# A change to a kernel

A Trainium2 kernel in Tile. Each change is traced through the code before it is run; then its result is given, and at the end why.

## The inputs

From the reference program:

~~~python
D_MODEL = 1024
BATCH = 1
SEQ = 2048
DEPTH = 1
ATTN_HEADS = 8
ATTN_KV_HEADS = 2
ATTN_HEAD_DIM = 64
WINDOW = 128
DN_HEADS = 4
DN_KEY_DIM = 128
DN_VALUE_DIM = 128
CONV_WIDTH = 4
CHUNK = 64
D_FF = 4 * D_MODEL
LN_EPS = 1e-5
RMS_EPS = 1e-6
DEEPNORM_ALPHA = (2 * DEPTH) ** 0.25
DEEPNORM_BETA = (8 * DEPTH) ** -0.25
ATTN_Q_W = ATTN_HEADS * ATTN_HEAD_DIM
ATTN_KV_W = ATTN_KV_HEADS * ATTN_HEAD_DIM
DN_QK_W = DN_HEADS * DN_KEY_DIM
DN_V_W = DN_HEADS * DN_VALUE_DIM
DN_CONV_W = 2 * DN_QK_W + DN_V_W
GATE_W = 2 * D_MODEL
SPLIT_POINTS = (
    ATTN_Q_W,
    ATTN_Q_W + ATTN_KV_W,
    ATTN_Q_W + 2 * ATTN_KV_W,
    ATTN_Q_W + 2 * ATTN_KV_W + DN_CONV_W,
    ATTN_Q_W + 2 * ATTN_KV_W + DN_CONV_W + DN_V_W,
    ATTN_Q_W + 2 * ATTN_KV_W + DN_CONV_W + DN_V_W + DN_HEADS,
    ATTN_Q_W + 2 * ATTN_KV_W + DN_CONV_W + DN_V_W + 2 * DN_HEADS,
)
IN_WIDTH = ATTN_Q_W + 2 * ATTN_KV_W + DN_CONV_W + DN_V_W + 2 * DN_HEADS + GATE_W
_drawn_inputs = setup_inputs
def setup_inputs(seed: int = 0) -> dict:
    key = jax.random.key(seed)
    ks = jax.random.split(key, 16)
    f32 = jnp.float32
    x = jax.random.normal(ks[0], (BATCH, SEQ, D_MODEL), f32)
    w_in = jax.random.normal(ks[1], (DEPTH, D_MODEL, IN_WIDTH), f32) * D_MODEL ** -0.5
    conv_w = jax.random.normal(ks[2], (DEPTH, CONV_WIDTH, DN_CONV_W), f32) * CONV_WIDTH ** -0.5
    attn_sinks = jax.random.normal(ks[3], (DEPTH, ATTN_HEADS), f32) * 0.5
    dn_a_log = jnp.log(jax.random.uniform(ks[4], (DEPTH, DN_HEADS), f32, 1.0, 16.0))
    dt = jnp.exp(jax.random.uniform(ks[5], (DEPTH, DN_HEADS), f32, float(np.log(1e-3)), float(np.log(1e-1))))
    dn_dt_bias = dt + jnp.log(-jnp.expm1(-dt))
    dn_norm_w = 1.0 + 0.02 * jax.random.normal(ks[6], (DEPTH, DN_VALUE_DIM), f32)
    w_attn_out = jax.random.normal(ks[7], (DEPTH, ATTN_Q_W, D_MODEL), f32) * ATTN_Q_W ** -0.5
    w_dn_out = jax.random.normal(ks[8], (DEPTH, DN_V_W, D_MODEL), f32) * DN_V_W ** -0.5
    w_out = jax.random.normal(ks[9], (DEPTH, D_MODEL, D_MODEL), f32) * (D_MODEL ** -0.5 * DEEPNORM_BETA)
    ln1_g = 1.0 + 0.02 * jax.random.normal(ks[10], (DEPTH, D_MODEL), f32)
    ln1_b = 0.02 * jax.random.normal(ks[11], (DEPTH, D_MODEL), f32)
    w_up = jax.random.normal(ks[12], (DEPTH, D_MODEL, D_FF), f32) * D_MODEL ** -0.5
    w_down = jax.random.normal(ks[13], (DEPTH, D_FF, D_MODEL), f32) * (D_FF ** -0.5 * DEEPNORM_BETA)
    ln2_g = 1.0 + 0.02 * jax.random.normal(ks[14], (DEPTH, D_MODEL), f32)
    ln2_b = 0.02 * jax.random.normal(ks[15], (DEPTH, D_MODEL), f32)
    return {"x": x, "w_in": w_in, "conv_w": conv_w, "attn_sinks": attn_sinks,
            "dn_a_log": dn_a_log, "dn_dt_bias": dn_dt_bias, "dn_norm_w": dn_norm_w,
            "w_attn_out": w_attn_out, "w_dn_out": w_dn_out, "w_out": w_out,
            "ln1_g": ln1_g, "ln1_b": ln1_b, "w_up": w_up, "w_down": w_down,
            "ln2_g": ln2_g, "ln2_b": ln2_b}
def setup_inputs(seed=0):
    import zlib
    import numpy as np
    out = dict(_drawn_inputs(seed))
    spreads = {}
    factors = {'attn_sinks': 200.0,
     'dn_a_log': 3.529,
     'dn_norm_w': 26.677,
     'ln1_g': 2.793,
     'ln1_b': 2.695,
     'ln2_g': 23.622,
     'ln2_b': 23.582,
     'w_attn_out': 5.894}
    for name, (base, spread) in spreads.items():
        noise = np.random.default_rng([zlib.crc32(name.encode()), seed]).standard_normal(out[name].shape)
        drawn = base * np.exp(spread * noise) if base else spread * noise
        out[name] = __import__('jax').numpy.asarray(drawn.astype(out[name].dtype))
    for name, factor in factors.items():
        out[name] = (out[name] * factor).astype(out[name].dtype)
    return out
~~~

## The kernel

This version passes the check below. Parts that the changes do not touch are left out, as marked.

~~~python
from contextlib import ExitStack, nullcontext
import concourse.bass as bass
import concourse.tile as tile
from concourse import mybir
from concourse._compat import with_exitstack
from concourse.masks import make_identity
F32 = mybir.dt.float32
F32R = mybir.dt.float32r
AF = mybir.ActivationFunctionType
ALU = mybir.AluOpType
PSUM = bass.MemoryType.PSUM
DRAM = bass.MemoryType.DRAM
P = 128
T = 2048
D = 1024
NK = D // P
TQ = 512
NQ = T // TQ
DFF = 4096
ALPHA = 2.0 ** 0.25
LN_EPS = 1e-5
EPS = 1e-6
NEG = -1e30
COL_AQ, COL_AK, COL_AV = 0, 512, 640
COL_DN, COL_DZ, COL_DB = 768, 2304, 2816
COL_GA, COL_GB = 2824, 3848
def bc(ap, n):
    return ap.unsqueeze(2).to_broadcast([ap.shape[0], ap.shape[1], n])
def bc_mid(ap, n):
    return ap.unsqueeze(1).to_broadcast([ap.shape[0], n, ap.shape[1]])
def flat(ap):
    return ap.rearrange("p a b -> p (a b)")
@with_exitstack
def hybrid_layer(ctx: ExitStack, tc: tile.TileContext, x, w_in, conv_w, sinks, a_log, dt_bias, norm_w,
                 w_attn, w_dn, w_out, ln1_g, ln1_b, w_up, w_down, ln2_g, ln2_b, out):
    nc = tc.nc
    V, A, G, PE = nc.vector, nc.scalar, nc.gpsimd, nc.tensor
    x = x[0]
    out = out[0]
    w_in, w_attn, w_dn, w_out, w_up, w_down = (w[0] for w in (w_in, w_attn, w_dn, w_out, w_up, w_down))
    uid = [0]
    def new(pool, shape, tag, bufs, dt=F32):
        uid[0] += 1
        name = f"{tag}_{uid[0]}"
        n = 1
        for s_ in shape[1:]:
            n *= s_
        if n < 64 and pool in tiny:
            pool = tiny[pool]
        if pool in offchip or n % 32 == 0:
            return pool.tile(shape, dt, tag=tag, name=name, bufs=bufs)
        t = pool.tile([shape[0], -(-n // 32) * 32], dt, tag=tag, name=name, bufs=bufs)[:, 0:n]
        if len(shape) == 2:
            return t
        names = "abc"[0:len(shape) - 1]
        return t.rearrange(f"p ({' '.join(names)}) -> p {' '.join(names)}", **dict(zip(names, shape[1:])))
    offchip = []
    tiny = {}
    dram = ctx.enter_context(tc.tile_pool(name="dram", bufs=1, space=DRAM))
# ... lines 60 to 62 left out
    tg_d = [new(dram, [P, 2 * NK, TQ], f"tg{q}", 1) for q in range(NQ)]
    x1_d = [new(dram, [P, D], f"x1{t}", 1) for t in range(T // P)]
    def pool(stack, name, **kw):
        p_ = stack.enter_context(tc.tile_pool(name=name, bufs=1, reuse_waits="tile", **kw))
        if kw:
            offchip.append(p_)
        return p_
# ... lines 70 to 74 left out
    WB = 2
    NG = 5
    H_EVAC, H_CONV, H_GRAM, H_BI = 6, 36, 12, 300
    H_INV, H_R, H_VN, H_ST = 11, 8, 8, 8
    H_S, H_T, H_O, H_A0, H_X = 24, 20, 10, 100, 3
    HP = 600
    BI = V
    ST = nc.gpsimd
    BO = nc.sync
    LO = V
# ... lines 85 to 87 left out
    def split(raw, hi, lo, lo_eng=None):
        A.activation(hi, raw, AF.Copy)
        (lo_eng or V).tensor_tensor(lo, raw, hi, ALU.subtract)
    wpools = [wpool]
    turn = [0]
    def raw_tile(shape):
        return new(wpools[turn[0] % len(wpools)], [P] + shape, "w", 3 * WB)
    def weights(src, shape, lo_eng=None, load=None):
        raw = raw_tile(shape)
        wp = wpools[turn[0] % len(wpools)]
        turn[0] += 1
        hi = new(wp, [P] + shape, "w", 3 * WB, F32R)
        lo = new(wp, [P] + shape, "w", 3 * WB, F32R)
        with tc.high_priority(offset=HP):
            if load is None:
                nc.sync.dma_start(raw, src)
            else:
                load(raw)
            split(raw, hi, lo, lo_eng)
        return hi, lo
    def acc_bank(shape=(P, TQ)):
        return new(pj, list(shape), "pj", 2)
    def rows(t0):
        return x[t0:t0 + P, :]
    def product(pp, wh, wl, xh, xl, nk, k0=0):
        n = 0
        for k in range(nk):
            for a, b in ((wh, xh), (wh, xl), (wl, xh)):
                PE.matmul(pp, lhsT=a[:, k0 + k, :], rhs=b[k // 4][:, k % 4, :], start=n == 0, stop=n == 3 * nk - 1)
                n += 1
    with ExitStack() as st:
# ... lines 119 to 127 left out
        def start(gen, wait=0):
            streams.append([gen, wait])
        def tick():
            for s_ in list(streams):
# ... lines 132 to 142 left out
        def drive(*fills):
            for fill in fills:
                for n in fill:
                    for _ in range(n):
                        tick()
        def drain():
            n = 0
            while streams:
                tick()
                n += 1
                assert n < 100000
# ... lines 154 to 173 left out
        def only(*gens):
            for gen in gens:
                for n in gen:
                    yield n
# ... lines 178 to 180 left out
        def load_db():
            nc.sync.dma_start(wdb_raw, w_in[:, COL_DB:COL_DB + 8].rearrange("(k p) c -> p k c", p=P))
            split(wdb_raw, wdb[:, :, 0:8], wdb[:, :, 8:16])
        def decay_half(dbp, xt_, kh):
            for k in range(4 * kh, 4 * kh + 4):
                for n in range(2):
                    PE.matmul(dbp, lhsT=wdb[:, k, :], rhs=xt_[n][kh][:, k % 4, :], start=k == 0 and n == 0, stop=k == 7 and n == 1)
                    yield 1
# ... lines 189 to 239 left out
        junk = new(sb, [P, P], "junk", 1)
        for q in range(NQ):
            xh, xl = xn
            done = {}
            def count(key):
                done[key] = done.get(key, 0) + 1
            def reached(key, n):
                return lambda: done.get(key, 0) >= n
# ... lines 248 to 268 left out
            def small(tag, bufs=1):
                return new(sb, [P, 4, 4], tag, bufs)
            def bank(shape=(P, 4, P)):
                return new(ps, list(shape), "d", 4)
            def t2(dt=F32):
                return new(sb, [P, 4, P], "t2", 6, dt)
# ... lines 275 to 278 left out
            def decay_proj():
                yield from decay_half(dbp0, (xh, xl), 1)
                start(decay(dbp0), 6)
                yield 1
# ... lines 283 to 342 left out
            def token_major(src):
                tp = bank()
                for c in range(4):
                    PE.transpose(tp[:, c, :], src[:, c, :], ident)
                return tp
            def key(h, which):
                dst = kq[:, h, :, which * P:which * P + P]
                def later():
                    tp = token_major(dst)
                    ssum = (ssk, ssq)[which]
                    for c in range(4):
                        A.activation(junk, tp[:, c, :], AF.Square, accum_out=ssum[:, c, h:h + 1])
                    if which == 0:
                        V.tensor_tensor(kd[:, :, h, :], tp, bc(kdec[:, :, h], P), ALU.mult)
                    count("qk")
                    return
                    yield
                def evac(pp):
                    conv((4, 0)[which] + h, dst, pp)
                    start(later(), H_CONV)
                return proj(COL_DN + ((4, 0)[which] + h) * P, evac, LO if which and h < 2 else G)
            def value(h):
                def later(vf):
                    tp = token_major(vf)
                    V.tensor_tensor(vs[:, :, h, :], tp, bc(vsc[:, :, h], P), ALU.mult)
                    count("v")
                    return
                    yield
                def evac(pp):
                    vf = new(sb, [P, 4, P], "vf", 1)
                    conv(8 + h, vf, pp)
                    start(later(vf), H_CONV)
                return proj(COL_DN + (8 + h) * P, evac, LO)
# ... lines 376 to 384 left out
                def halves(c, hp):
                    src = kq[:, 2 * hp:2 * hp + 2, c, :]
                    hi, lo = (t2(F32R).rearrange("p (h w) t -> p h (w t)", h=2) for _ in range(2))
                    split(src, hi, lo, V)
                    return hi, lo
# ... lines 390 to 458 left out
            def four(lhsT, rhs):
                r = bank()
                for h in range(4):
                    PE.matmul(r[:, h, :], lhsT=lhsT(h), rhs=rhs(h), start=True, stop=True)
                return r
# ... lines 464 to 505 left out
            def scan():
                nonlocal state
                yield reached("v", 4)
                for c in range(4):
# ... lines 510 to 531 left out
                    state = new(sb, [P, 4, P], "state", 2)
                    if s_old is not None:
                        for h in range(4):
                            V.scalar_tensor_tensor(state[:, h, :], s_old[:, h, :], egl[:, c, h:h + 1], sp[:, h, :], ALU.mult, ALU.add)
                    else:
                        V.tensor_copy(state, sp)
                    op = four(lambda h: at[:, c, h, :], lambda h: vn[:, h, :])
                    if s_old is not None:
                        V.tensor_tensor(o, op, o, ALU.add)
                    else:
                        V.tensor_copy(o, op)
                    sso = new(sb, [P, 4], "sso", 2)
                    for h in range(4):
                        A.activation(junk, o[:, h, :], AF.Square, accum_out=sso[:, h:h + 1])
                    V.scalar_tensor_tensor(sso, sso, 1.0 / P, eqc[:, c, :], ALU.mult, ALU.add)
                    ro = new(sb, [P, 4], "ro", 2)
# ... lines 548 to 553 left out
            def gate(h):
                def later(dz):
                    otp = bank()
                    for c in range(4):
                        PE.transpose(otp[:, c, :], vs[:, c, h, :], ident)
                    V.scalar_tensor_tensor(dz, flat(otp), nw[:, 0:1], dz, ALU.mult, ALU.mult)
                    ST.dma_start(yb_d[q][:, h, :], dz)
                    return
                    yield
                def evac(pp):
                    th = new(late, [P, TQ], "th", 1)
                    A.activation(th, pp, AF.Tanh, scale=0.5)
                    dz = new(late, [P, TQ], "dz", 2)
                    V.scalar_tensor_tensor(dz, th, 1.0, pp, ALU.add, ALU.mult)
                    start(later(dz), reached("on", 1))
                return proj(COL_DZ + h * P, evac)
            def merge_gate(m):
                def evac(pp):
                    tg = new(late, [P, TQ], "tg", 2)
                    A.activation(tg, pp, AF.Tanh, scale=0.5)
                    ST.dma_start(tg_d[q][:, m, :], tg)
                return proj(COL_GA + m * P, evac)
            def keys_evac(pp):
# ... lines 577 to 580 left out
                for j in range(2):
                    src = pp[64 * j:64 * j + 64, :]
                    own = slice(64 * j, 64 * j + 64)
                    oth = slice(64 - 64 * j, 128 - 64 * j)
                    A.activation(kh_all[own, j, P:], src, AF.Copy)
                    A.activation(kh_all[oth, j, P:], src, AF.Copy)
# ... lines 587 to 589 left out
                def later(vf):
                    vtp = new(ps, [P, 4, P], "at", 2)
                    for c in range(4):
                        PE.transpose(vtp[:, c, :], vf[:, c, :], ident)
                    for j in range(2):
                        src = vtp[:, :, 64 * j:64 * j + 64]
                        hi = v_all[:, 1:5, j, 64 * j:64 * j + 64]
                        A.activation(hi, src, AF.Copy)
                        V.tensor_tensor(v_all[:, 1:5, j, 64 - 64 * j:128 - 64 * j], src, hi, ALU.subtract)
                    count("av")
                    return
                    yield
# ... lines 602 to 605 left out
            def query(i):
                def evac(pp):
                    qs_ = new(sb, [P, 2, TQ], "qs", 4, F32R)
                    for hh in range(2):
                        own = slice(64 * hh, 64 * hh + 64)
                        oth = slice(64 - 64 * hh, 128 - 64 * hh)
                        A.activation(qs_[own, hh, :], pp[own, :], AF.Copy, scale=-0.125)
                        V.scalar_tensor_tensor(qs_[oth, hh, :], pp[own, :], -0.125, qs_[own, hh, :], ALU.mult, ALU.subtract)
                    qtiles[i] = qs_
                return proj(COL_AQ + i * P, evac)
            def attend(par):
                yield reached("av", 1)
                yield reached("gram", 1)
                yield (H_A0 if q < NQ - 1 else 20) + par * (H_S + H_T + H_O) // 2
                for i in range(4):
                    j = i // 2
                    yield lambda: i in qtiles
                    yield H_EVAC
                    qs_ = qtiles[i]
                    jr = slice(64 * j, 64 * j + 64)
                    jo = slice(64 - 64 * j, 128 - 64 * j)
                    for n in range(par, 4, 2):
                        qsl = slice(n * P, (n + 1) * P)
                        ksl = slice(n * P, n * P + 256)
                        sp = new(ps, [P, 2, 256], "at", 2)
                        for hh in range(2):
                            PE.matmul(sp[:, hh, :], lhsT=qs_[:, hh, qsl], rhs=kh_all[:, j, ksl], start=True, stop=False)
                            PE.matmul(sp[:, hh, :], lhsT=qs_[:, hh, qsl], rhs=kl_all[:, j, ksl], start=False, stop=True)
                        pr = new(sb, [P, 2, P + 1], "pr", 2)
                        G.tensor_copy(pr[:, :, P], nsink[:, 2 * i:2 * i + 2])
                        mx = new(sb, [P, 6], "mx", 2)
                        first = q == 0 and n == 0
                        A.activation(pr[:, :, 0:P], sp[:, :, P:], AF.Copy)
                        if first:
                            none = new(sb, [P, 2, P], "ot", 2)
                            G.memset(none, -NEG)
                        V.copy_predicated(pr[:, :, 0:P], later_key, none if first else sp[:, :, 0:P])
                        V.tensor_reduce(mx[:, 0:2], pr, mybir.AxisListType.X, ALU.min)
                        for hh in range(2):
# ... lines 645 to 655 left out
                        parts = [(own, n + 1)]
                        if not first:
                            prev = new(sb, [P, 2, 2, P], "ptl", 2, F32R)
                            G.affine_select(r4(prev), r4(own), [[0, 4], [-1, P]], ALU.is_gt, 0.0, 0, 1)
# ... lines 660 to 664 left out
                        for t, kb in parts:
                            for s_ in range(2):
                                PE.matmul(flat(op), lhsT=v_all[:, kb, j, :], rhs=flat(t[:, s_]), start=m == 0, stop=m == 2 * len(parts) - 1)
                                m += 1
                        ot = new(sb, [P, 2, P], "ot", 2)
# ... lines 670 to 674 left out
            def matrices():
                yield reached("decay", 1)
                yield from decay_matrices()
            def delta():
                yield reached("qk", 8)
                yield reached("dec", 4)
                yield 4
                yield from gram()
            first = key(0, 1)
            if q == 0:
                start(transpose_x(0, 1, xn), 3)
                for _ in range(12):
                    next(first)
                    tick()
                drain()
# ... lines 690 to 696 left out
            fills += [query(0), query(1)] + [value(h) for h in range(4)]
            mg = [merge_gate(m) for m in range(2 * NK)]
            fills += mg[0:NG] + [query(2), query(3)] + mg[NG:]
            fills += [gate(h) for h in range(4)]
            if q + 1 < NQ:
                xn = ([], [])
                drive(*fills[:-2])
                for f in fills[-2:]:
                    n = 0
                    while n < 12:
                        for _ in range(next(f)):
                            tick()
                        n += 1
# ... lines 710 to 712 left out
                drive(decay_half(dbp0, xn, 0))
            else:
                drive(*fills)
            drain()
# ... lines 717 to 720 left out
    lnpool = pool(ctx, "lnpool")
    lnt = pool(ctx, "lnt")
    offchip.append(lnt)
    wpools[:] = [wpool, wpool2]
    x1t_d = [new(dram, [P, 2, 2, 4, TQ], f"x1t{s}", 1) for s in range(2)]
    xsum_d = [new(dram, [P, 4, 4 * TQ], f"xsum{s}", 1) for s in range(2)]
    def slot(dt=F32R):
        t = new(wpools[turn[0] % 2], [P, 2, TQ], "w", 3 * WB, dt)
        turn[0] += 1
        return t
    def xslot(i, shape=(2, 4, TQ), dt=F32R):
        p_ = (xpool2, xpool2, xpool, xpool, xpool3, xpool3, xpool3)[i]
        return new(p_, [P] + list(shape), f"x{i}", 1, dt)
    rall = new(rpool, [P, 4, D], "r", 1)
    rn = [0]
    def row_tile():
        rn[0] += 1
        return rall[:, (rn[0] - 1) % 4, :]
    def layer_norm(*args, **kw):
        for _ in norm_steps(*args, **kw):
            pass
    def norm_steps(r, gt, bt_, mh, dst, stats=None, halves=False):
        if stats is None:
            stats = new(lnt, [P, 2, 6], "bn", 2)
            for i in range(2):
                V.bn_stats(stats[:, i, :], r[:, i * 512:(i + 1) * 512])
        mv = new(lnt, [P, 2], "mv", 2)
        V.bn_aggr(mv, stats.rearrange("p a b -> p (a b)"))
        rs = new(lnt, [P, 1], "rs", 2)
        V.tensor_scalar(rs, mv[:, 1:2], LN_EPS, None, ALU.add)
        G.tensor_tensor(rs, rs, mh, ALU.pow)
        yield
        parts = [slice(0, 512), slice(512, 1024)] if halves else [slice(0, D)]
        for c in parts:
            V.scalar_tensor_tensor(r[:, c], r[:, c], mv[:, 0:1], gt[:, c], ALU.subtract, ALU.mult)
        for c in parts:
            V.scalar_tensor_tensor(r[:, c], r[:, c], rs, bt_[:, c], ALU.mult, ALU.add)
            (nc.sync if halves else ST).dma_start(dst[:, c], r[:, c])
    def block_sums(t):
        G.tensor_tensor(t[:, 0], t[:, 1], t[:, 0], ALU.subtract)
        G.tensor_tensor(t[:, 1], t[:, 3], t[:, 1], ALU.subtract)
        yield
        G.tensor_tensor(t[:, 3], t[:, 3], t[:, 0], ALU.subtract)
        G.tensor_tensor(t[:, 2], t[:, 2], t[:, 3], ALU.subtract)
    def x_sums(s, tile_, n):
        for c in range(4 * TQ // n):
            cs = slice(c * n, c * n + n)
            t = tile_(c)
            G.dma_start(t, x1t_d[s].rearrange("p a b k t -> p (a b) (k t)")[:, :, cs])
            yield
            yield from block_sums(t)
            ST.dma_start(xsum_d[s][:, :, cs], t)
            yield
    SEVEN = (("A11", "B11", "X"), ("S1", "T1", "Z"), ("S2", "T2", "X"), ("A12", "B21", "Y"),
             ("S3", "T3", "X"), ("S4", "B22", "Z"), ("A22", "T4", "X"))
    LEFT = [a for a, _, _ in SEVEN]
    RIGHT = [b for _, b, _ in SEVEN]
    HOME = {"B11": 0, "T1": 1, "T2": 2, "T3": 3, "B21": 4, "B22": 5, "T4": 6}
    SUMS = {"T1": 0, "T3": 1, "T4": 2, "T2": 3}
    def x_source(s, name):
        if name in SUMS:
            return xsum_d[s][:, SUMS[name], :]
        return x1t_d[s][:, int(name[1]) - 1, int(name[2]) - 1].rearrange("p k t -> p (k t)")
    def x_half(s, i, hf, dst, raw):
        name = RIGHT[i]
        cs = slice(hf * D, hf * D + D)
        nc.sync.dma_start(raw, x_source(s, name)[:, cs])
        yield
        if hf == 0:
# ... lines 790 to 796 left out
    def x_operand(s, name, dst, raws, q, rest=0):
# ... lines 798 to 800 left out
        dst[name] = (hi, lo)
        parts = [(raw, slice(i * D, i * D + D)) for i, raw in enumerate(raws)]
        for raw, cs in parts:
            q.dma_start(raw, src[:, cs])
# ... lines 805 to 807 left out
        for raw, cs in parts:
            A.activation(hi[:, cs], raw, AF.Copy)
        yield
        for raw, cs in parts:
            V.tensor_tensor(lo[:, cs], raw, hi[:, cs], ALU.subtract)
    def run(steps):
        for _ in steps:
            pass
    xops = [{}, {}]
    norms = []
    gt = new(lnpool, [P, D], "lng", 1)
    bt_ = new(lnpool, [P, D], "lnb", 1)
    mh = new(lnt, [P, 24], "mh", 1)[:, 0:1]
    new(lnt, [P, 8], "pad", 1)
    with ExitStack() as st:
        sb = pool(st, "b_sb")
        ps = pool(st, "b_ps", space=PSUM)
        def prepare(q):
            ys = []
            for i, src in enumerate((ya_d[q], yb_d[q])):
                t = xslot(2 * (q % 2) + i)
                yh, yl = t[:, 0], t[:, 1]
                for hf in range(2):
                    hs = slice(2 * hf, 2 * hf + 2)
                    raw = stage[:, 2 * i + hf]
                    if q == 0:
                        with tc.high_priority(offset=HP):
                            loads.append(nc.sync.dma_start(raw, src[:, hs, :]))
                    else:
                        G.dma_start(raw, src[:, hs, :])
                    split(raw, yh[:, hs, :], yl[:, hs, :])
                ys.append((yh, yl))
            return ys
        stage = xslot(5, (4, 2, TQ), F32)
        turned = []
        loads = []
        ready = prepare(0)
        V.memset(mh, -0.5)
        tgs = xslot(4, (8, TQ), F32)
        tgn = 0
        def turn_rows(r, t):
            s, th, tb = t // 8, t // 4 % 2, t % 4
            for kh in range(2):
                ps_ = acc_bank((P, 4, P))
                for k in range(4):
                    PE.transpose(ps_[:, k, :], r[:, (kh * 4 + k) * P:(kh * 4 + k + 1) * P], ident)
                xt = new(sb, [P, 4, P], "xt", 2)
                A.activation(xt, ps_, AF.Copy)
                G.dma_start(x1t_d[s][:, kh, th, :, tb * P:tb * P + P], xt)
        for q in range(NQ):
            t0 = q * TQ
            ys = ready
            lastq = q == NQ - 1
            mgh = xslot(6, (NK, TQ))
            mgl = new(sb, [P, NK, TQ], "mgl", 1, F32R)
            if q == NQ - 1:
                sums = x_sums(0, lambda c: stage[:, 2 * (c % 2):2 * (c % 2) + 2].rearrange("p a b t -> p (a b) t"), TQ)
            for m in range(NK):
                gates = []
                for i in range(2):
                    th = tgs[:, tgn % 6, :]
                    tgn += 1
                    lastg = G.dma_start(th, tg_d[q][:, i * NK + m, :])
                    gates.append(th)
                if q == 0 and m == 6:
                    with tc.issue_after(lastg.ins):
                        G.dma_start(gt, ln1_g[0].partition_broadcast(P))
                        G.dma_start(bt_, ln1_b[0].partition_broadcast(P))
                if m > 0 and norms:
                    r, t = norms.pop(0)
                    layer_norm(r, gt, bt_, mh, x1_d[t])
                    turned.append((r, t, m + 3))
                if turned and turned[0][2] <= m:
                    turn_rows(*turned.pop(0)[:2])
                if m == 4 and not lastq:
                    with tc.issue_after(lastg.ins):
                        ready = prepare(q + 1)
                if lastq:
                    next(sums, None)
                    next(sums, None)
                ms = slice(m * P, (m + 1) * P)
                def load_y(raw):
                    wa = w_attn.rearrange("(j t d) c -> j d t c", j=2, t=4)
                    for j in range(2):
                        nc.sync.dma_start(raw[64 * j:64 * j + 64, 0:4, :], wa[j][:, :, ms])
                    nc.sync.dma_start(raw[:, 4:8, :], w_dn[:, ms].rearrange("(k p) c -> p k c", p=P))
                with (tc.issue_after(loads[-1].ins) if q == 0 and m >= 2 else nullcontext()):
                    wh, wl = weights(None, [NK, P], load=load_y)
                for i in range(2):
                    yh, yl = ys[i]
                    pp = new(ps, [P, TQ], "b", 6)
                    product(pp, wh, wl, [yh], [yl], 4, 4 * i)
                    V.scalar_tensor_tensor(gates[i], gates[i], 1.0, pp, ALU.add, ALU.mult)
                V.tensor_tensor(gates[0], gates[0], gates[1], ALU.add)
                A.activation(mgh[:, m, :], gates[0], AF.Copy, scale=0.5)
                V.scalar_tensor_tensor(mgl[:, m, :], gates[0], 0.5, mgh[:, m, :], ALU.mult, ALU.subtract)
            while turned:
                turn_rows(*turned.pop(0)[:2])
            early = iter(("B11", "T1", "T2", "T3", "B21")) if lastq else iter(())
            ne = 0
            if lastq:
                for _ in sums:
                    pass
            rt = []
            for tb in range(4):
                r = row_tile()
                with tc.issue_after(lastg.ins):
                    G.dma_start(r, rows(t0 + tb * P))
                rt.append(r)
            with tc.manual_schedule(engines={V.engine, A.engine}) if lastq else nullcontext():
                def out_weights(n):
                    ch, kk = divmod(n, 4)
                    cs = slice(ch * 512, ch * 512 + 512)
                    return weights(w_out[kk * 256:kk * 256 + 256, cs].rearrange("(k p) c -> p k c", p=P), [2, 512])
                ready_w = [out_weights(0), out_weights(1)]
                begun = []
                for ch in range(2):
                    cs = slice(ch * 512, ch * 512 + 512)
                    accs = [new(ps, [P, 512], "b", 6) for _ in range(4)]
                    for kk in range(4):
                        wh, wl = ready_w.pop(0)
                        if ch * 4 + kk + 2 < 8:
                            ready_w.append(out_weights(ch * 4 + kk + 2))
                        for steps in begun:
                            run(steps)
                        begun = []
                        name = next(early, None)
                        if name:
                            with tc.issue_after(lastg.ins):
                                begun.append(x_operand(0, name, xops[0], [flat(stage[:, 2 * (ne % 2) + i]) for i in range(2)], G))
                                next(begun[0])
                            ne += 1
                        for tb in range(4):
                            ts_ = slice(tb * P, tb * P + P)
                            for k in range(2):
                                kg = 2 * kk + k
                                for n, (a, b) in enumerate(((mgh, wh), (mgh, wl), (mgl, wh))):
                                    PE.matmul(accs[tb], lhsT=a[:, kg, ts_], rhs=b[:, k, :], start=kg == 0 and n == 0, stop=kg == 7 and n == 2)
                    for tb in range(4):
                        V.scalar_tensor_tensor(rt[tb][:, cs], rt[tb][:, cs], ALPHA, accs[tb], ALU.mult, ALU.add)
            for tb in range(4):
                norms.append((rt[tb], q * 4 + tb))
    NG = DFF // TQ
    NP = DFF // 256
# ... lines 952 to 956 left out
    def up_weights(p, dst):
        r = [slot(F32) for _ in range(2)]
        for i in range(2):
            c0 = p * 256 + i * P
            nc.sync.dma_start(r[i].rearrange("p a (k c) -> p (a k) c", c=P), w_up[:, c0:c0 + P].rearrange("(k p) c -> p k c", p=P))
        a11, a12, a21, a22 = r[0][:, 0, :], r[0][:, 1, :], r[1][:, 0, :], r[1][:, 1, :]
        raw = {}
        def hi(name, src):
            t = slot()
            dst[name] = (t[:, 0, :], t[:, 1, :])
            raw[name] = src
            A.activation(t[:, 0, :], src, AF.Copy)
        def lo(name):
            h, l = dst[name]
            V.tensor_tensor(l, raw[name], h, ALU.subtract)
# ... lines 972 to 999 left out
    BEFORE = 6
    def down_sums():
        jobs = [(g, k, slice(ch * 256, ch * 256 + 256)) for g in range(NG) for k in range(2) for ch in range(2)]
        def load(g, k, cs):
            t = row_tile().rearrange("p (n c) -> p n c", n=4)
            for i in range(2):
                src = w_down[g * TQ + k * 256 + i * P:g * TQ + k * 256 + i * P + P, :]
                G.dma_start(t[:, 2 * i:2 * i + 2, :], src.rearrange("p (j c) -> p j c", j=2)[:, :, cs])
            return t
        ready_t = None
        for i, (g, k, cs) in enumerate(jobs):
            t = ready_t or load(g, k, cs)
            yield
            steps = block_sums(t)
            next(steps)
            yield
            ready_t = load(*jobs[i + 1]) if BEFORE <= i < len(jobs) - 1 else None
            run(steps)
            ST.dma_start(wsum_d[g][:, :, k, cs], t)
            yield "turn" if i == BEFORE - 1 else None
    def late_rows(r0):
        xin = row_tile()
# ... lines 1022 to 1026 left out
        for kh in range(2):
# ... lines 1028 to 1032 left out
            yield
    def hidden(g, tq, dst):
        s, u = tq // 2, tq % 2
        def load(i):
            n = min(2, len(LEFT) - i)
            raw = slot(F32)
            nc.sync.dma_start(raw[:, 0:n], h_d[g][s][:, u, i:i + n].rearrange("p n k c -> p n (k c)"))
            return raw
        def hi(i):
            h, l = slot(), slot()
            for n in range(2):
                dst[LEFT[i + n]] = (h[:, n, :], l[:, n, :])
            A.activation(h, raw, AF.Copy)
            return h, l
        def lo(parts):
            V.tensor_tensor(parts[1], raw_, parts[0], ALU.subtract)
        raw = load(0)
        yield
        yield
        parts, raw_ = hi(0), raw
        raw = load(2)
        yield
        lo(parts)
        yield
        parts, raw_ = hi(2), raw
        raw = load(4)
        yield
        lo(parts)
        yield
        parts, raw_ = hi(4), raw
        raw = load(6)
        yield
        lo(parts)
# ... lines 1066 to 1074 left out
    def down_operand(g, i, dst, raw):
        name = RIGHT[i]
        o = dn[0] % 8
        dn[0] += 1
        while len(dx) <= o // 2:
            dx.append(xslot(len(dx), (2, 2, 2, TQ)))
        t = dx[o // 2][:, o % 2]
        dst[name] = (t[:, 0], t[:, 1])
        if name in SUMS:
            nc.sync.dma_start(raw, wsum_d[g][:, SUMS[name]])
        else:
            nc.sync.dma_start(raw, wd[g][int(name[1]) - 1][int(name[2]) - 1])
        yield
        yield
        A.activation(t[:, 0], raw, AF.Copy)
        yield
        V.tensor_tensor(t[:, 1], raw, t[:, 0], ALU.subtract)
        yield
    def side_work():
        rest = list(norms)
        for r, t in rest:
            steps = norm_steps(r, gt, bt_, mh, x1_d[t])
            next(steps)
            yield
            yield
            run(steps)
            yield
            yield
# ... lines 1103 to 1108 left out
    ENGINES = {e.engine for e in (V, A, G, nc.sync)}
    bops, hops = {}, {}
    ahead = []
    def go_on():
        for steps in list(ahead):
            if next(steps, ahead) is ahead:
                ahead.remove(steps)
    with ExitStack() as st:
        sb = pool(st, "u_sb")
        st.enter_context(tc.manual_schedule(engines=ENGINES))
        all_wops, loaded = [{}], []
        def load_up(n):
            all_wops.append({})
            loaded.append(up_weights(n % NP, all_wops[-1]))
            next(loaded[-1])
        run(up_weights(0, all_wops[0]))
        load_up(1)
        for name in ("B22", "T4"):
            ahead.append(x_operand(0, name, xops[0], [flat(slot(F32)) for _ in range(2)], nc.sync, 2))
        go_on()
        side = side_work()
        part = None
        halves, places = [], []
        BEGIN = [1, 2, 2, 3, 3, 4, 5, 5, 6, 7, 8, 9, 10, 11]
        def turn_half(at):
            h = at + 4
            if h == 0:
                assert part == "turn"
                places.extend([row_tile() for _ in range(4)] + [new(lnpool, [P, D], name, 1) for name in ("lng", "lnb")])
            halves.append(x_half(1, h // 2, h % 2, xops[1], places[h % 6]))
            next(halves[-1])
        after = []
        for s in range(2):
            xo = xops[s]
            for p in range(NP):
                wo = all_wops.pop(0)
                turn_over = s == 0 and p == NP - 1
                final = s == 1 and p == NP - 1
                banks = {b: new(fps, [P, TQ], b, 2) for b in "XYZ"}
                kept, h = {}, {}
                g, k2 = p // 2, p % 2
                def tile_c():
                    return new(sb, [P, TQ], "c", 11)
                def keep(name, bank):
                    kept[name] = tile_c()
                    A.activation(kept[name], bank, AF.Copy)
                def out_block(name, bank, other):
                    c = h[name] = tile_c()
                    if other is None:
                        A.activation(c, bank, AF.Relu)
                    else:
                        V.tensor_tensor(c, bank, kept[other], ALU.add)
                        A.activation(c, c, AF.Relu)
                    A.activation(c, c, AF.Square)
                def storing(g=g, s=s, k2=k2):
                    def store(name, t):
                        nc.sync.dma_start(h_d[g][s][:, :, LEFT.index(name), k2, :], t.rearrange("p (u c) -> p u c", u=2))
                    return store
                store = storing()
                def h_sums(h=h, store=store, eng=G if turn_over else V):
                    s1 = tile_c()
                    eng.tensor_tensor(s1, h["A21"], h["A22"], ALU.add)
# ... lines 1171 to 1180 left out
                    yield
                for n, (a, b, bank) in enumerate(SEVEN):
                    dst = banks[bank]
                    ah, al = wo[a]
                    if b not in xo:
                        go_on()
                    bh, bl = xo[b]
                    first = n in (0, 1, 3)
                    for k in range(4):
                        ks = slice(k * P, k * P + P)
                        xs = slice(k * TQ, k * TQ + TQ)
                        for m, (l, r) in enumerate(((ah, bh), (ah, bl), (al, bh))):
                            PE.matmul(dst, lhsT=l[:, ks], rhs=r[:, xs], start=first and k == 0 and m == 0,
                                      stop=k == 3 and m == 2, skip_group_check=not first)
                    for steps in after:
                        next(steps, None)
                    at = (s * NP + p - (NP - 1)) * 7 + n
                    for _ in range(BEGIN.count(at)):
                        ahead.append(halves.pop(0))
                    go_on()
                    if n == 0:
                        ahead.append(hidden(0, 0, hops) if final else loaded.pop(0))
                        if final:
                            next(ahead[-1])
                    if n == 6 and s * NP + p + 2 < 2 * NP:
                        load_up(s * NP + p + 2)
                    if n == 0:
# ... lines 1208 to 1213 left out
                        out_block("A11", dst, "P1")
                        store("A11", h["A11"])
                    elif n == 4:
                        out_block("A22", dst, "P5")
                        store("A22", h["A22"])
                    elif n == 5:
                        out_block("A21", dst, "U2")
                    else:
                        out_block("A12", dst, None)
                        store("A12", h["A12"])
                        after = [h_sums()]
                    if -4 <= at < 10:
                        turn_half(at)
                    if at >= 13 and not final:
                        next(side, None)
                        next(side, None)
                    elif part != "turn" and n < 6:
                        part = next(side)
                    if final:
                        if n == 0:
                            lnc = [new(lnpool, [P, D], "lng", 1), new(lnpool, [P, D], "lnb", 1)]
                        for i in {0: (0, 1), 3: (2, 3), 6: (4, 5)}.get(n, ()):
                            ahead.append(down_operand(0, i, bops, lnc[i % 2].rearrange("p (k c) -> p k c", k=2)))
                            next(ahead[-1])
                if final:
                    for steps in after:
                        run(steps)
        assert next(side, None) is None
    fstack.close()
    with ExitStack() as st:
        sb = pool(st, "d_sb")
        ps = pool(st, "d_ps", space=PSUM)
        st.enter_context(tc.manual_schedule(engines=ENGINES))
        acc = {}
        def tiles_of(tq):
            return [8 * (tq // 2) + 4 * half + 2 * (tq % 2) + j for half in range(2) for j in range(2)]
        def load_acc(tq):
            big = acc[tq] = xslot(3 + tq, (4, D), F32) if tq else new(rpool, [P, 4, D], "r", 1)
            for i, t in enumerate(tiles_of(tq)):
                (nc.sync if tq else G).dma_start(big[:, i, :], x1_d[t])
        touched = set()
        def add(tq, half, ch, bank):
            dst = acc[tq][:, 2 * half:2 * half + 2, ch * TQ:ch * TQ + TQ]
            V.scalar_tensor_tensor(dst, dst, 1.0 if (tq, half, ch) in touched else ALPHA, bank, ALU.mult, ALU.add)
            touched.add((tq, half, ch))
        def norm_out(r, t, end):
            junk = new(sb, [P, D], "dr", 5)
            st_ = new(lnt, [P, 4], "st", 4)
            A.activation(junk, r, AF.Copy, accum_out=st_[:, 0:1])
            yield
            V.tensor_scalar(st_[:, 1:2], st_[:, 0:1], -1.0 / D, None, ALU.mult)
            V.scalar_tensor_tensor(junk, r, st_[:, 1:2], gt, ALU.add, ALU.mult)
            A.activation(r, r, AF.Square, bias=st_[:, 1:2], accum_out=st_[:, 2:3])
            yield
            V.tensor_scalar(st_[:, 3:4], st_[:, 2:3], 1.0 / D, LN_EPS, ALU.mult, ALU.add)
            G.tensor_tensor(st_[:, 3:4], st_[:, 3:4], mh, ALU.pow)
            yield
            if end:
                V.scalar_tensor_tensor(r, junk, st_[:, 3:4], bt_, ALU.mult, ALU.add)
                nc.sync.dma_start(out[t * P:t * P + P, :], r)
                return
            A.activation(junk, junk, AF.Copy, scale=st_[:, 3:4])
            yield
            G.tensor_tensor(r, junk, bt_, ALU.add)
            ST.dma_start(out[t * P:t * P + P, :], r)
            yield
        load_acc(0)
        for g in range(NG):
            bo = bops
            bops = {}
            last = g == NG - 1
            if g == 2:
                gt = new(lnpool, [P, D], "lng", 1)
                nc.sync.dma_start(gt, ln2_g[0].partition_broadcast(P))
                bt_ = new(lnpool, [P, D], "lnb", 1)
                nc.sync.dma_start(bt_, ln2_b[0].partition_broadcast(P))
            for tq in range(4):
                ho = hops
                hops = {}
                end = last and tq == 3
                tl = tiles_of(tq)
                banks = {"X": new(ps, [P, 2, TQ], "X", 2), "Y": new(ps, [P, 2, TQ], "Y", 1), "Z": new(ps, [P, 2, TQ], "Z", 1)}
                stats = [new(lnt, [P, 2, 6], f"bl{j}", 1) for j in range(2)] if end else None
                for n, (a, b, bank) in enumerate(SEVEN):
                    if a not in ho or b not in bo:
                        go_on()
                    ah, al = ho[a]
                    bh, bl = bo[b]
                    first = n in (0, 1, 3)
                    dst = banks[bank]
                    for j in range(2):
                        for k in range(2):
                            ks = slice(k * 256 + j * P, k * 256 + j * P + P)
                            for m, (l, r) in enumerate(((ah, bh), (ah, bl), (al, bh))):
                                PE.matmul(dst[:, j], lhsT=l[:, ks], rhs=r[:, k], start=first and k == 0 and m == 0,
                                          stop=k == 1 and m == 2, skip_group_check=not first)
                    go_on()
                    if n == 0 and not end:
                        ahead.append(hidden(g + (tq + 1) // 4, (tq + 1) % 4, hops))
                        next(ahead[-1])
                    add(tq, *((0, 0), (1, 1), (0, 1), (0, 0), (1, 1), (0, 1), (1, 0))[n], dst)
                    if g == 0 and tq < 3 and n == 1:
                        load_acc(tq + 1)
                    if last and n == 5:
                        ahead += [norm_out(acc[tq][:, j, :], tl[j], end) for j in range(2)]
                    if end and n == 4:
                        for j in range(2):
                            V.bn_stats(stats[j][:, 1, :], acc[tq][:, 2 + j, TQ:])
                    if last and n == 6:
                        for j in range(2):
                            r, t = acc[tq][:, 2 + j, :], tl[2 + j]
                            if end:
                                V.bn_stats(stats[j][:, 0, :], r[:, 0:TQ])
                                ahead.append(norm_steps(r, gt, bt_, mh, out[t * P:t * P + P, :], stats[j], True))
                            else:
                                ahead.append(norm_out(r, t, end))
                    if g == 0 and tq == 0 and n == 0:
                        ahead.append(down_operand(0, 6, bo, new(sb, [P, 2, TQ], "dr", 5)))
                        next(ahead[-1])
                    if not last:
                        i = 0 if (tq, n) == (1, 3) else n + 1 if tq == 3 and n < 6 else None
                        if i is not None:
                            ahead.append(down_operand(g + 1, i, bops, new(sb, [P, 2, TQ], "dr", 5)))
                            next(ahead[-1])
        while ahead:
            go_on()
_INS = ["x", "w_in", "conv_w", "attn_sinks", "dn_a_log", "dn_dt_bias", "dn_norm_w", "w_attn_out", "w_dn_out", "w_out",
        "ln1_g", "ln1_b", "w_up", "w_down", "ln2_g", "ln2_b"]
_OUTS = [((1, 2048, 1024), "float32")]
def kernel(**inputs):
    import numpy as _np
    import concourse.bacc as _bacc
    import concourse.tile as _tile
    from concourse import mybir as _mybir
    from concourse.bass_utils import run_bass_kernel_spmd as _run
    nc = _bacc.Bacc("TRN2", target_bir_lowering=False, num_devices=1)
    arrays, args = {}, []
    for name in _INS:
        a = _np.ascontiguousarray(inputs[name])
        arrays[f"in_{name}_dram"] = a
        args.append(nc.dram_tensor(f"in_{name}_dram", a.shape, _mybir.dt.from_np(a.dtype), kind="ExternalInput").ap())
    for i, (shape, dtype) in enumerate(_OUTS):
        dt = _mybir.dt.from_np(_np.dtype(dtype))
        args.append(nc.dram_tensor(f"out_{i}_dram", shape, dt, kind="ExternalOutput").ap())
    with _tile.TileContext(nc) as tc:
        hybrid_layer(tc, *args)
    r = _run(nc, [arrays], core_ids=[0])
    got = tuple(r.results[0][f"out_{i}_dram"] for i in range(len(_OUTS)))
    return got[0]
~~~

## The check

Each version is built for the chip and then run in the instruction-level simulator with its race detector on. The run must end, and the outputs must be finite and agree with the reference within bounds. A version can fail by a data race, a semaphore race, a deadlock, NaN or inf, wrong values, a read of memory that it has not written, or a refusal by the build. The simulator fills memory that was never written with NaN and refuses most reads of bytes that still belong to an earlier tile. Tile gives a tile its slot at its first write; tiles of one tag take their slots in the order in which the code first writes them, while other ready work may be reordered; a deadlock over slots is found when the kernel is built.

## Change 1, to the kernel above

~~~diff
--- before.py
+++ after.py
@@ -854,6 +854,15 @@
                 xt = new(sb, [P, 4, P], "xt", 2)
                 A.activation(xt, ps_, AF.Copy)
                 G.dma_start(x1t_d[s][:, kh, th, :, tb * P:tb * P + P], xt)
+        def y_weights(m):
+            ms = slice(m * P, (m + 1) * P)
+            def load_y(raw):
+                wa = w_attn.rearrange("(j t d) c -> j d t c", j=2, t=4)
+                for j in range(2):
+                    nc.sync.dma_start(raw[64 * j:64 * j + 64, 0:4, :], wa[j][:, :, ms])
+                loads.append(nc.sync.dma_start(raw[:, 4:8, :], w_dn[:, ms].rearrange("(k p) c -> p k c", p=P)))
+            with (tc.issue_after(loads[-1].ins) if len(loads) < 20 else nullcontext()):
+                return weights(None, [NK, P], load=load_y)
         for q in range(NQ):
             t0 = q * TQ
             ys = ready
@@ -867,8 +876,14 @@
                 for i in range(2):
                     th = tgs[:, tgn % 6, :]
                     tgn += 1
-                    lastg = G.dma_start(th, tg_d[q][:, i * NK + m, :])
+                    if q > 0 or m > 2:
+                        lastg = G.dma_start(th, tg_d[q][:, i * NK + m, :])
                     gates.append(th)
+                wy = y_weights(m) if q == 0 else None
+                if q == 0 and m < 3:
+                    with tc.issue_after(loads[-1].ins):
+                        for i, th in enumerate(gates):
+                            loads.append(nc.sync.dma_start(th, tg_d[q][:, i * NK + m, :]))
                 if q == 0 and m == 6:
                     with tc.issue_after(lastg.ins):
                         G.dma_start(gt, ln1_g[0].partition_broadcast(P))
@@ -885,14 +900,7 @@
                 if lastq:
                     next(sums, None)
                     next(sums, None)
-                ms = slice(m * P, (m + 1) * P)
-                def load_y(raw):
-                    wa = w_attn.rearrange("(j t d) c -> j d t c", j=2, t=4)
-                    for j in range(2):
-                        nc.sync.dma_start(raw[64 * j:64 * j + 64, 0:4, :], wa[j][:, :, ms])
-                    nc.sync.dma_start(raw[:, 4:8, :], w_dn[:, ms].rearrange("(k p) c -> p k c", p=P))
-                with (tc.issue_after(loads[-1].ins) if q == 0 and m >= 2 else nullcontext()):
-                    wh, wl = weights(None, [NK, P], load=load_y)
+                wh, wl = wy or y_weights(m)
                 for i in range(2):
                     yh, yl = ys[i]
                     pp = new(ps, [P, TQ], "b", 6)
@@ -1256,7 +1264,7 @@
             dst = acc[tq][:, 2 * half:2 * half + 2, ch * TQ:ch * TQ + TQ]
             V.scalar_tensor_tensor(dst, dst, 1.0 if (tq, half, ch) in touched else ALPHA, bank, ALU.mult, ALU.add)
             touched.add((tq, half, ch))
-        def norm_out(r, t, end):
+        def norm_out(r, t):
             junk = new(sb, [P, D], "dr", 5)
             st_ = new(lnt, [P, 4], "st", 4)
             A.activation(junk, r, AF.Copy, accum_out=st_[:, 0:1])
@@ -1268,15 +1276,12 @@
             V.tensor_scalar(st_[:, 3:4], st_[:, 2:3], 1.0 / D, LN_EPS, ALU.mult, ALU.add)
             G.tensor_tensor(st_[:, 3:4], st_[:, 3:4], mh, ALU.pow)
             yield
-            if end:
-                V.scalar_tensor_tensor(r, junk, st_[:, 3:4], bt_, ALU.mult, ALU.add)
-                nc.sync.dma_start(out[t * P:t * P + P, :], r)
-                return
             A.activation(junk, junk, AF.Copy, scale=st_[:, 3:4])
             yield
             G.tensor_tensor(r, junk, bt_, ALU.add)
             ST.dma_start(out[t * P:t * P + P, :], r)
             yield
+        norms_ = []
         load_acc(0)
         for g in range(NG):
             bo = bops
@@ -1293,7 +1298,7 @@
                 end = last and tq == 3
                 tl = tiles_of(tq)
                 banks = {"X": new(ps, [P, 2, TQ], "X", 2), "Y": new(ps, [P, 2, TQ], "Y", 1), "Z": new(ps, [P, 2, TQ], "Z", 1)}
-                stats = [new(lnt, [P, 2, 6], f"bl{j}", 1) for j in range(2)] if end else None
+                stats = [new(lnt, [P, 2, 6], f"bl{j}", 1) for j in range(4)] if end else None
                 for n, (a, b, bank) in enumerate(SEVEN):
                     if a not in ho or b not in bo:
                         go_on()
@@ -1314,19 +1319,20 @@
                     add(tq, *((0, 0), (1, 1), (0, 1), (0, 0), (1, 1), (0, 1), (1, 0))[n], dst)
                     if g == 0 and tq < 3 and n == 1:
                         load_acc(tq + 1)
-                    if last and n == 5:
-                        ahead += [norm_out(acc[tq][:, j, :], tl[j], end) for j in range(2)]
-                    if end and n == 4:
+                    rows_ = [acc[tq][:, j, :] for j in range(4)]
+                    if last and not end and n >= 5:
+                        ahead += [norm_out(rows_[2 * (n - 5) + j], tl[2 * (n - 5) + j]) for j in range(2)]
+                    if end and n >= 3:
                         for j in range(2):
-                            V.bn_stats(stats[j][:, 1, :], acc[tq][:, 2 + j, TQ:])
-                    if last and n == 6:
-                        for j in range(2):
-                            r, t = acc[tq][:, 2 + j, :], tl[2 + j]
-                            if end:
-                                V.bn_stats(stats[j][:, 0, :], r[:, 0:TQ])
-                                ahead.append(norm_steps(r, gt, bt_, mh, out[t * P:t * P + P, :], stats[j], True))
-                            else:
-                                ahead.append(norm_out(r, t, end))
+                            half, ch = ((0, 0), (1, 1), (0, 1), (1, 0))[n - 3]
+                            V.bn_stats(stats[2 * half + j][:, ch, :], rows_[2 * half + j][:, ch * TQ:ch * TQ + TQ])
+                    if end and n >= 5:
+                        for j in range(2 * (n - 5), 2 * (n - 5) + 2):
+                            t = tl[j]
+                            if n == 6:
+                                run(norms_.pop(0))
+                            norms_.append(norm_steps(rows_[j], gt, bt_, mh, out[t * P:t * P + P, :], stats[j], True))
+                            next(norms_[-1])
                     if g == 0 and tq == 0 and n == 0:
                         ahead.append(down_operand(0, 6, bo, new(sb, [P, 2, TQ], "dr", 5)))
                         next(ahead[-1])
@@ -1335,8 +1341,9 @@
                         if i is not None:
                             ahead.append(down_operand(g + 1, i, bops, new(sb, [P, 2, TQ], "dr", 5)))
                             next(ahead[-1])
-        while ahead:
-            go_on()
+        assert not ahead
+        for steps in norms_:
+            run(steps)
 _INS = ["x", "w_in", "conv_w", "attn_sinks", "dn_a_log", "dn_dt_bias", "dn_norm_w", "w_attn_out", "w_dn_out", "w_out",
         "ln1_g", "ln1_b", "w_up", "w_down", "ln2_g", "ln2_b"]
 _OUTS = [((1, 2048, 1024), "float32")]
~~~

### Trace

1. The diff, hunk by hunk.
 - `y_weights(m)`: the body of the old inline `load_y`. The last DMA is appended to `loads`, and the `issue_after` condition is now `len(loads) < 20`. Tag "w", `nc.sync` queue.
 - Gate loads: for q == 0, m < 3 they move from G to `nc.sync`, after that m's weights. `lastg` is set only when `q > 0 or m > 2`. Buffer `tgs`, source `tg_d[0]`.
 - `wh, wl = wy or y_weights(m)` replaces the inline code.
 - `norm_out` loses `end` and its early-return branch. `norms_ = []` is added.
 - `stats`: tags bl0..bl3 instead of bl0, bl1, in `lnt`.
 - Last tq: all four row blocks use `bn_stats` plus `norm_steps` through `norms_`; tq < 3 keeps `norm_out`.
 - The tail: `assert not ahead`, then `run` of each generator in `norms_`.

2. New names in the first part. `loads` is filled by `prepare(0)`: two sources times two halves, so 4 entries before any call; `loads[-1]` exists. `wy` is a non-empty tuple for q == 0, so `wy or ...` does not load twice. For q > 0 `wy` is None and `y_weights(m)` runs where the inline code stood. The inner `for i, th` leaves `i` at 1, but the later `for i in range(2)` rebinds it. `ms` served only `load_y` and is now local to `y_weights`.

3. Counts in `loads`. m=0: 4 → 5 (weights) → 7 (gates). m=1: 8, 10. m=2: 11, 13. m=3..7: 14 to 18. At q=1, m=0 sees 18 and m=1 sees 19, so both still take an edge to the preceding weights DMA; m=2 sees 20 and takes `nullcontext()`. These two extra edges point at older sync instructions, so they are harmless backward edges.

4. Can the sync order close a cycle with the slots of "w"? The chain is stage loads, weights 0, gates 0, weights 1, gates 1, weights 2, gates 2, weights 3, and so on. Each m takes 3 tiles, the two pools alternate, and each has `3 * WB` = 6 slots, so m=4 is the first to wait, on m=0's tiles. Those are freed by the split and the matmuls of m=0, which need the stage loads and weights 0. The gates of m=0 precede too, and the "b" banks (6) drain through V using gates 0. Nothing in that wait points at a later sync instruction. The `out_weights` DMAs have high priority and no edge, but in each pool they share tag "w", whose first writes keep code order, so they come after weights 6 in one pool and after weights 7 in the other. No cycle is found.

5. Does every gate tile have a writer before its reader? m=0 uses `tgs` rows 0,1; m=1 rows 2,3; m=2 rows 4,5; m=3 returns to rows 0,1 through G. For m < 3 the sync DMAs write the same `th` views that are appended to `gates`, and they are traced before `V.scalar_tensor_tensor(gates[i], gates[i], 1.0, pp, ...)`. At m=3 the G write follows V and A reads of rows 0,1 on another queue; Tile's access tracking carries that dependency as for any tile. The source `tg_d[0]` was stored by `ST.dma_start(tg_d[q][:, m, :], tg)`, a tracked DRAM tile. Both DMAs are plain fp32 copies; the Trainium skill's DMA page names SP as an issuer for those.

6. Is `lastg` read before it is set? In q=0 the uses are at m == 4 (`prepare(q + 1)`), at m == 6 and at the row loads after the loop. The first assignment is at m=3. This closes.

7. Statistics against finality, for `end`. The adds go (0,0), (1,1), (0,1), (0,0), (1,1), (0,1), (1,0) for n = 0..6. The last add to (0,0) is n=3, to (1,1) n=4, to (0,1) n=5, to (1,0) n=6. The new table `((0, 0), (1, 1), (0, 1), (1, 0))[n - 3]` matches exactly. So stats[0], stats[1] get ch 0 at n=3 and ch 1 at n=5; stats[2], stats[3] get ch 1 at n=4 and ch 0 at n=6. Each `bn_stats` is traced after `add` in the same trip, on 512 columns as before. Both six-value groups are written before `bn_aggr`.

8. The `norms_` sequence. At n=5 generators 0 and 1 are made and stepped to their `yield`: `bn_aggr`, rs, pow. At n=6, j=2: generator 0 is finished, then generator 2 starts; j=3: generator 1 is finished, then generator 3 starts. The tail runs 2 and 3. Tags "mv" and "rs" have 2 slots. Generator 2's "mv" takes generator 0's slot, and all of generator 0's reads were traced before. Under `manual_schedule` V issues generator 0's work first; it waits only on G's earlier pow. No slot deadlock.

9. Do rows get overwritten early? Generators 0 and 1 rewrite rows 0,1 in place at n=6, while the n=6 `add` touches `acc[3][:, 2:4, 0:512]` only. Rows 2,3 are rewritten after all their statistics. Arithmetic: (r − mean)·gt, then ·rs + bt_, the form the old end path used for rows 2,3; gt and bt_ hold ln2 since g == 2. Destinations are `out[t * P:t * P + P, :]` with t = tl[j], four distinct blocks, each written once.

10. Does `assert not ahead` hold? Without `end`, `norm_out` needs six `next` calls (five yields). The pair from tq=2, n=6 is appended after that trip's `go_on`, so tq=3's calls at n=0..5 finish it, and it is removed at n=5. The n=5 pair ends one trip sooner. `hidden` for tq=3 is appended at tq=2, n=0 with one `next`, followed by up to 6 + 7 calls, 14 in all. Seven yields are printed; some of its lines are left out, and must hold the last conversion, so exhaustion is not proven but is well within reach. `down_operand` is not added when `last`; the final one of g=6 has four yields and dozens of calls. Nothing is appended to `ahead` in tq=3.

11. Slots for "dr" and "st". At most four `norm_out` are live, against 5 and 4 slots; the end path now takes none of either.

12. Space. Two more [P, 2, 6] fp32 tiles of 48 bytes each in `lnt`: 96 bytes per partition before rounding. The pool totals are in lines left out, so no sum can be formed; the growth is very small.

13. Weighing. No fault was found. Remaining doubts are the unformed space total and the left-out end of `hidden` under the assertion. The riskiest new access is the reuse of the "mv"/"rs" slots by generators 2 and 3; `run(norms_.pop(0))` ahead of each new generator closes it. The forecast is that the version passes.

Verdict before the run: it passes the check (chance of passing: 87 in 100).

### Result

The version passed the check. It also gave the right result on a Trainium2 chip.

## Why change 1 passed

A near version deadlocked:

~~~text
DeadlockException: Deadlock detected!
Tile mv_3898_23876 (needed by I-23877, InstBNStatsAggregate from kernel.py::748) is waiting for a slot of tag 'mv' of pool 'lnt' (bufs=2); all of that tag's slots are held by mv_3894_23851, mv_3896_23856.
If the tiles on a line above must be live at the same time, raise bufs= for their tag or give some of them another tag.
  line 1363, in kernel: with _tile.TileContext(nc) as tc:
~~~

From that version to this one:

~~~diff
--- before.py
+++ after.py
@@ -1330,4 +1330,6 @@
                         for j in range(2 * (n - 5), 2 * (n - 5) + 2):
                             t = tl[j]
+                            if n == 6:
+                                run(norms_.pop(0))
                             norms_.append(norm_steps(rows_[j], gt, bt_, mh, out[t * P:t * P + P, :], stats[j], True))
                             next(norms_[-1])
~~~

It could most easily have broken at the two slots of tag "mv" in `lnt`. `norm_steps` takes `mv = new(lnt, [P, 2], "mv", 2)` and `rs` before its `yield`, and still reads both after it. The last row group now makes four such generators: two at n == 5 and two at n == 6.

`if n == 6: run(norms_.pop(0))` finishes generator 0 before generator 2 takes its slot, and generator 1 before generator 3. At most two are half done at any time, and the tail runs generators 2 and 3.

The near version lacks exactly those two lines. Its message has mv_3898 (generator 2), needed by a `BNStatsAggregate`, waiting while mv_3894 and mv_3896 (likely generators 0 and 1) hold both slots. Their remaining reads were written only in the tail loop, after generator 2's `bn_aggr`, so neither slot could come free first.

The rule comes from the message and from `tc.manual_schedule(engines=ENGINES)`, which by its name keeps the code's order on V (the stated slot order alone lets other ready work be reordered): there a holder's last reads must not be written behind the first write, on the same engine, of the next tile that needs its slot.

The trace in hindsight. The forecast was right, and step 8 decided it. Recounted: `loads` grows 4, 7, 10, 13, then 18, and q == 1 adds two more edges; the table for n = 3..6 matches each block's last add; `norm_out` has five yields, so the tq == 2 pairs end at n == 4 and n == 5 of tq == 3; `hidden` can get up to 14 calls.

Step 10 rested partly on left-out lines of `hidden`; the build settles `assert not ahead`. Step 12 could form no space total, and the build settles that too. Step 4's "m=4 is the first to wait" leaves out any weights that `proj`, not printed, put in `wpool`; the run shows no cycle there. The correct chip run agrees.

To carry over. When a change makes more split generators that take a tag's slots before a yield and read them after it, count how many are half done at once against `bufs`, and check that each is finished in code before the next one needs its slot.
